# A change to a kernel

A Trainium2 kernel in Tile. Each change is traced through the code before it is run; then its result is given, and at the end why.

## The inputs

From the reference program:

~~~python
D_MODEL = 1024
BATCH = 1
SEQ = 512
DEPTH = 2
GRID_W = 64
CTX_LEN = 256
Q_BLOCK = 128
EPS = 1e-6
ROPE_BASE = 10000.0
H_A = 8
Q_LORA = 384
KV_LORA = 256
NOPE_A = 64
ROPE_A = 32
V_A = 64
H_B = 4
DH_B = 64
V_B = 2 * DH_B
D_FF = 2816
CONV_W = 3
QKV_B = H_B * 2 * DH_B
IN_W = Q_LORA + KV_LORA + ROPE_A + 3 * QKV_B + 2 * D_MODEL
N_EVEN = (DEPTH + 1) // 2
N_ODD = DEPTH // 2
POOL_WINDOWS = (2, 4, 8, 16)
POOL_GROUPS = 4
POOL_WIDTH = D_MODEL // 2
POOL_GDIM = POOL_WIDTH // POOL_GROUPS
SGU_GROUPS = 4
SGU_WIDTH = D_MODEL // 2
SGU_GDIM = SGU_WIDTH // SGU_GROUPS
SGU_CHUNK = 128
EVEN_IN = POOL_WIDTH + 2 * SGU_WIDTH
EVEN_MIX = POOL_WIDTH + SGU_WIDTH
NSA_HEADS = 8
NSA_KV_GROUPS = 2
NSA_HPG = NSA_HEADS // NSA_KV_GROUPS
NSA_HEAD_DIM = 64
NSA_WIDTH = NSA_HEADS * NSA_HEAD_DIM
NSA_KV_WIDTH = NSA_KV_GROUPS * NSA_HEAD_DIM
CMP_BLOCK = 32
CMP_STRIDE = 16
CMP_HIDDEN = 128
SEL_BLOCK = 64
SEL_TOPK = 16
WINDOW = 512
FORCE_SCORE = 1.0e4
ROPE_THETA = 500000.0
def setup_inputs(seed=0):
    out = dict(first_inputs(seed))
    for name, value in second_inputs(seed + 1).items():
        if name != "x":
            out[name + "_2"] = value
    return out
def setup_inputs(seed=0):
    import zlib
    import numpy as np
    out = dict(_drawn_inputs(seed))
    spreads = {}
    factors = {'g_mix': 8.0,
     'g_ffn': 3.745,
     'g_q': 8.0,
     'g_kv': 8.0,
     'lam_q1': 7.201,
     'lam_k1': 8.0,
     'lam_q2': 6.692,
     'lam_k2': 7.873,
     'g_sub': 8.0,
     'conv_b': 8.0,
     'ev_sgu_ln_b_2': 6.504,
     'od_cmp_k_pos_2': 8.0}
    for name, (base, spread) in spreads.items():
        noise = np.random.default_rng([zlib.crc32(name.encode()), seed]).standard_normal(out[name].shape)
        drawn = base * np.exp(spread * noise) if base else spread * noise
        out[name] = __import__('jax').numpy.asarray(drawn.astype(out[name].dtype))
    for name, factor in factors.items():
        out[name] = (out[name] * factor).astype(out[name].dtype)
    return out
~~~

## The kernel

This version passes the check below. Parts that the changes do not touch are left out, as marked.

~~~python
import contextlib
import itertools
import math
import numpy as np
import concourse.bass as bass
import concourse.tile as tile
from concourse import mybir
F32 = mybir.dt.float32
F32R = mybir.dt.float32r
I32 = mybir.dt.int32
BF16 = mybir.dt.bfloat16
AF = mybir.ActivationFunctionType
# ... lines 13 to 16 left out
D = 1024
KD = 8
T = 512
TC = 256
TJ = T + TC
L = 2
# ... lines 23 to 28 left out
COLS = {}
# ... lines 30 to 51 left out
def _units(w, ktiles, cols):
    a = w.reshape(-1, 128, w.shape[1])[ktiles][:, :, cols]
    return np.ascontiguousarray(a.transpose(1, 0, 2)).reshape(128, -1)
# ... lines 55 to 65 left out
        for m0 in range(0, KD, step):
            out.append(np.concatenate([_units(w, np.arange(k0, k0 + nk), np.arange(m * 128, m * 128 + 128))
                                       for m in range(m0, m0 + step)], axis=1))
    return out
def _rope_perm():
    r = np.arange(128)
    q, s, i = r // 32, (r % 32) // 16, r % 16
    return s * 64 + 16 * q + i
def _layout(inp):
    g = {k: np.asarray(v) for k, v in inp.items()}
    a = {}
    a["xT"] = np.ascontiguousarray(g["x"][0].T.reshape(KD, 128, T))
# ... lines 78 to 84 stand in the diff
        u = []
        o_ckv, o_kr, o_dq, o_dk, o_dv, o_ga, o_gb = 384, 640, 672, 1184, 1696, 2208, 3232
        ga, gb = _mtiles(w, np.arange(o_ga, o_gb)), _mtiles(w, np.arange(o_gb, o_gb + D))
        for m in range(KD):
            u += [ga[m], gb[m]]
        u += _wide(w, np.arange(o_dv, o_ga))
        dq, dk = _mtiles(w, np.arange(o_dq, o_dk)), _mtiles(w, np.arange(o_dk, o_dv))
        for h in range(H_B):
            u += [dq[h], dk[h]]
        u += _mtiles(w, np.arange(0, o_ckv)) + _mtiles(w, np.arange(o_ckv, o_kr))
        kr = np.arange(o_kr, o_dq)
        u += _mtiles(w, np.concatenate([np.arange(o_kr - 64, o_kr), kr, kr[_swap(32, 8)]]))
        w_in.append(np.stack(u))
        uq, ukv = g["w_uq"][l], g["w_ukv"][l]
        qu = []
        for p in range(4):
            parts = []
            for h in (2 * p, 2 * p + 1):
                b = h * 96
                r = np.arange(b + 64, b + 96)
                parts.append(_units(uq, np.arange(3), np.concatenate([np.arange(b, b + 96), r[_swap(32, 8)]])))
            kn = np.concatenate([np.arange(h * 128, h * 128 + 64) for h in (2 * p, 2 * p + 1)])
            parts.append(_units(ukv, np.arange(2), kn))
            qu.append(np.concatenate(parts, axis=1))
# ... lines 109 to 112 left out
        w_br.append(np.stack([np.concatenate([ba[m], bb[m]], axis=1) for m in range(KD)]))
# ... lines 114 to 117 left out
    for n, v in (("w_in", w_in), ("w_quk", w_quk), ("w_va", w_va), ("w_br", w_br), ("w_out", w_out),
                 ("w_up", w_up), ("w_down", w_down)):
        a[n] = np.stack(v)
    a["lam"] = np.ascontiguousarray(np.stack([g["lam_q1"], g["lam_q2"], g["lam_k1"], g["lam_k2"]], axis=1))
    w = g["ev_w_in_2"][0]
    a["ev_in"] = np.stack(_mtiles(w, np.arange(0, 1024)) + _wide(w, np.arange(1024, 1536)))
    a["ev_pool"] = np.ascontiguousarray(g["ev_pool_w_2"][0].transpose(1, 0, 2)).reshape(128, 512)
    a["sgu_wT"] = np.ascontiguousarray(g["ev_sgu_w_2"][0].transpose(2, 0, 1)).reshape(128, 512)
    a["sgu_bias"] = np.ascontiguousarray(g["ev_sgu_b_2"][0])
# ... lines 127 to 155 left out
    a["cmp_pos"] = np.ascontiguousarray(np.stack(
        [g[f"od_cmp_{n}_pos_2"][0].reshape(16, 128).T for n in ("k", "v")], axis=1)).reshape(128, 32)
    wo = g["od_w_out_2"][0]
    rows = np.concatenate([np.arange(h * 64, h * 64 + 64) for j in range(4) for h in (j, 4 + j)]
                          + [np.arange(512, 1024)])
    a["od_out"] = np.stack(_mtiles(wo[rows]))
    a["pos"] = np.ascontiguousarray(g["positions_2"].astype(np.int32))
    cols = np.zeros((128, NCOLS), np.float32)
    def put(name, v):
        c0, n = COLS[name]
        cols[:, c0:c0 + n] = v.reshape(n, 128).T
# ... lines 167 to 189 left out
def _constants():
    a = {}
    a["ident"] = np.eye(128, dtype=np.float32)
    t = np.arange(T)
    rows, colsp = (t // 64).astype(np.float32), (t % 64).astype(np.float32)
    def axial(dr):
        q = dr // 4
        f = (np.float32(10000.0) ** (-np.arange(q, dtype=np.float32) / np.float32(q))).astype(np.float32)
        ang = np.stack([(rows if d < 2 * q else colsp) * f[d % q] for d in range(dr)])
# ... lines 199 to 213 left out
    tq = np.arange(T).reshape(4, 128)
    ok = (n[None, None, :] * 16 + 31 <= tq[:, :, None]) & (n < 31)
    a["cmp_mask"] = np.where(ok, 0, -1.0e30).astype(np.float32).transpose(1, 0, 2).reshape(128, 128)
# ... lines 217 to 225 left out
    a["pool_inv"] = inv.reshape(128, 64)
    return a
class Build:
    def __init__(self, nc, tc, io, stop=None):
        self.nc, self.tc, self.io, self.stop = nc, tc, io, stop
    def col(self, name, j=0, n=1):
        c0, _ = COLS[name]
        return self.cols[:, c0 + j:c0 + j + n]
    def small(self, n=8):
        return self.sm.tile([128, n], F32, name="sm", tag=f"sm{n}", bufs=12)
    def weights(self, ap, n=1024, spare=False, pool=False, raw=None):
        nc = self.nc
        if raw is None:
            raw = self.wp.tile([128, 1024], F32, name="wraw", tag="raw", bufs=self.nw[0])
        nc.sync.dma_start(raw[:, :n], ap)
        if spare and self.joint:
            hi, lo = (self.p6.tile([128, 2 * TJ], F32R, name="wspare", tag="u6", bufs=self.n6) for _ in range(2))
        elif spare:
            hi, lo = (self.p4.tile([128, 2 * T], F32R, name="wspare", tag="u4", bufs=self.n4) for _ in range(2))
        else:
            hi = self.wp.tile([128, 1024], F32R, name="whi", tag="whi", bufs=self.nw[1])
            lo = self.wp.tile([128, 1024], F32R, name="wlo", tag="wlo", bufs=self.nw[1])
        with self.ahead_by(self.W["pri"][self.phase]):
            nc.scalar.activation(hi[:, :n], raw[:, :n], AF.Copy)
            (nc.gpsimd if pool else nc.vector).tensor_sub(lo[:, :n], raw[:, :n], hi[:, :n].bitcast(F32))
        return hi, lo
    def ahead_by(self, n):
        return self.tc.high_priority(offset=n) if n else contextlib.nullcontext()
    def split(self, dst, src, rows=slice(0, 128), c=slice(None), scale=None, srows=None):
# ... lines 255 to 263 left out
    def mm(self, out, w, x, wcols, xcols, first, last, wrows=slice(0, 128), xrows=slice(0, 128)):
# ... lines 265 to 295 left out
    def parts(self, u):
        return u[:, 0, :], u[:, 1, :]
    def psJ(self):
        return self.pp.tile([128, 1024], F32, name="psJ", tag="J", bufs=self.banks[0])
    def psM(self):
        return self.pp.tile([128, 512], F32, name="psM", tag="M", bufs=self.banks[1])
    @contextlib.contextmanager
    def psum(self, *banks):
        with self.tc.tile_pool(name="pp", bufs=1, space=PSUM) as pp:
# ... lines 305 to 324 left out
    def prods(self, units, K, cs, ks=range(KD), first=True, last=True):
        for i, k in enumerate(ks):
            x = self.parts(K[k])
            for pieces, w, w0 in units:
                wc = slice(w0 + k * 128, w0 + k * 128 + 128)
                for a, b in ((0, 0), (0, 1), (1, 0)):
                    for c in cs:
                        for ps, c0, c1 in pieces:
                            lo, hi = max(c.start, c0), min(c.stop, c1)
                            if lo < hi:
                                self.nc.tensor.matmul(ps[:, lo - c0:hi - c0], w[a][:, wc], x[b][:, lo:hi],
                                                      start=first and i == 0 and a == b,
                                                      stop=last and i == len(ks) - 1 and a == 1)
            yield
    @staticmethod
    def run_all(g):
        for _ in g:
            pass
    def beside(self, main, side):
        for _ in main:
            next(side, None)
        self.run_all(side)
    def first_units(self, src, banks):
        ahead, self.ahead = self.ahead, []
# ... lines 349 to 355 left out
    def finish(self, units, K, ks, segs, take, chain, pace, nxt=(), end=None):
        nxt = iter(nxt)
# ... lines 358 to 373 left out
    def square(self, st, x, c, last, scale=1.0):
# ... lines 375 to 381 left out
        first = c.start not in st["n"]
# ... lines 383 to 395 left out
    def spread(self, r, n):
        row = self.psM()
        self.rowcast(row, r, n)
        return row[:, :n * 128]
    def ada(self, l, order, conds, slot):
        nc = self.nc
        for i, j in enumerate(order):
            raw = slot()
# ... lines 404 to 407 left out
    def ada_block(self, l, j, cnd, raw, pool=False):
        nc = self.nc
        m = self.mod[cnd][l][:, j:j + 1]
        if pool:
            nc.gpsimd.tensor_mul(raw, raw, self.silu[cnd])
            nc.scalar.activation(raw, raw, AF.Copy, scale=0.5, accum_out=m)
        else:
            nc.vector.scalar_tensor_tensor(self.junk, raw, 0.5, self.silu[cnd], op0=ALU.mult, op1=ALU.mult, accum_out=m)
        nc.vector.tensor_add(m, m, self.col(f"b_ada{l}", j))
    def step(self, n=1):
        for _ in range(n):
# ... lines 419 to 424 left out
    def silus(self):
        new = lambda: self.p4.tile([128, 1024], F32, name="silu", tag="p4", bufs=self.n4)
        self.junk, self.silu = new(), [new(), new()]
        for cnd, s in enumerate(self.silu):
            for half in range(2):
                ps = self.psM()
                for k in range(4):
                    c = self.cc[:, 2, 2 * (4 * half + k) + cnd:2 * (4 * half + k) + cnd + 1]
                    self.nc.tensor.transpose(ps[:, k * 128:k * 128 + 128], c.to_broadcast([128, 128]), self.ident)
                self.nc.scalar.activation(s[:, half * T:half * T + T], ps, AF.Copy)
# ... lines 435 to 448 left out
    def lin(self, ps, w, H, n, nk=KD, w0=0, wm=128, rows=128):
# ... lines 450 to 458 left out
    def gates(self, l, H, n, pre, out, apart=0):
        nc = self.nc
        w = {}
        def fetch(i):
            if i < len(jobs):
                w[i] = self.weights(self.io["w_in"][l, jobs[i][0]])
        def part(i, j, pieces, get):
            t = self.t3()
            def done(c0, c1, ps):
                nc.scalar.activation(t[:, c0:c1], ps, AF.Tanh, scale=0.5)
                if len(out) == j:
                    out.append(self.dp.tile([128, TJ], F32, name="gate", tag="gate", bufs=2 * KD))
                if c1 == pieces[-1][1]:
                    nc.scalar.dma_start(out[j][:, pieces[0][0]:c1], t[:, pieces[0][0]:c1])
            if get is not None:
                done(0, T, get)
                yield
            else:
                fetch(i + 1)
                yield from self.project(w.pop(i), H, n, done, pieces=pieces)
        lat, ctx = (0, T), (T, TJ)
        lone = max(apart, len(pre))
# ... lines 481 to 506 left out
    def project(self, w, H, n, done, nk=KD, w0=0, pieces=((0, T), (T, TJ))):
# ... lines 508 to 569 left out
        for half, r in ((0, lo), (1, up)):
# ... lines 571 to 577 left out
        for half, r, o in ((0, lo, up), (1, up, lo)):
# ... lines 579 to 655 left out
    def b_norm(self, l, h, nq):
# ... lines 657 to 669 left out
        for c0, c1 in ((0, T), (T, TJ)):
            if c0 < nq:
                row = self.psM()
# ... lines 673 to 679 left out
    def a_inputs(self, l, H, nq):
        nc = self.nc
        raw, acc2 = [], self.t3()
# ... lines 683 to 707 left out
        row = self.psJ()
        self.rowcast(row, r, 6)
        ckv = []
        for m in range(2):
            nc.vector.scalar_tensor_tensor(raw[m], raw[m], self.col(f"g_kv{l}", m), row[:, :TJ], op0=ALU.mult,
                                           op1=ALU.mult)
            u = self.u6()
            self.split(u, raw[m])
            ckv.append(u)
        kb = [self.u6() for _ in range(4)]
        for k in kb:
            self.split(k, kr[64:96], rows=slice(64, 96))
# ... lines 720 to 722 left out
        ps = self.psM()
        self.colsum(ps, acc, nq // 128)
        rq = self.rsqrt(ps[:, :nq // 128], nq // 128, 1.0 / 384, EPS)
        qscale = self.small()
# ... lines 727 to 729 left out
    def a_cq(self, l, m, H, nq, cq, acc):
        nc = self.nc
        w = self.weights(self.io["w_in"][l, 28 + m])
        u, s = self.u6(), acc if m == 0 else self.t3()
        def done(c0, c1, ps):
            self.split(u, ps, c=slice(c0, c1), scale=self.col(f"g_q{l}", m))
# ... lines 736 to 740 left out
    def a_project(self, l, p, nq):
        nc, a = self.nc, self.a
        w = self.weights(self.io["w_quk"][l, p])
        def done(c0, c1, ps):
            for i in range(2):
                self.split(a["kb"][(2 * p + i) % 4], ps[i * 64:i * 64 + 64], rows=slice(0, 64), c=slice(c0, c1))
        yield from self.project(w, a["ckv"], TJ, done, nk=2, w0=768)
        for i in range(2):
            t, s, q = self.t3(), self.t3(), self.u6()
            def done(c0, c1, ps):
                if c0:
                    self.split(q, ps[:96], rows=slice(0, 96), c=slice(c0, c1))
# ... lines 753 to 756 left out
                self.split(q, t[:96, :T], rows=slice(0, 96), c=slice(0, T))
# ... lines 758 to 765 left out
    def a_scores(self, h, nq):
        nc, a = self.nc, self.a
        a["P"][h] = []
        for t in range(4):
            S = self.psJ()
            self.a_score(S, h, t * 128, self.LAT)
            c = self.small()
# ... lines 773 to 776 left out
            nc.scalar.activation(P, S[:, :TJ], AF.Exp, bias=c[:, 1:2], scale=qs, accum_out=c[:, 2:3])
# ... lines 778 to 781 left out
        if nq > T:
            S = self.psJ().rearrange("p (a b) -> p a b", a=2)
            for t in range(2):
                self.a_score(S[:, t], h, T + t * 128, self.CTX)
            c = self.small()
# ... lines 787 to 789 left out
            for t in range(2):
                nc.scalar.activation(P[:, t * TC:t * TC + TC], S[:, t, :TC], AF.Exp, bias=c[:, 2 + t:3 + t],
# ... lines 792 to 798 left out
    def a_values(self, h, V, nq):
# ... lines 800 to 806 left out
        def done(o, c0, c1):
            nc.scalar.activation(s[:64, c0:c1], o[64:128, :c1 - c0], AF.Copy)
            nc.vector.tensor_add(oa[r, c0:c1], o[0:64, :c1 - c0], s[:64, c0:c1])
        o = self.psM()
# ... lines 811 to 815 left out
        if nq > T:
            o = self.psM()
# ... lines 818 to 827 left out
    def weave(*gens):
        live = [[0, i, *g] for i, g in enumerate(gens)]
        got = [None] * len(gens)
        while live:
            x = min(live, key=lambda x: x[4][0] + (x[4][1] - x[4][0]) * (x[0] + 0.5) / x[3] if len(x) > 4 else (x[0] + 0.5) / x[3])
            try:
                next(x[2])
                x[0] += 1
            except StopIteration as e:
                got[x[1]] = e.value
                live.remove(x)
        return got
    @staticmethod
    def part(gen, n):
        yield from itertools.islice(gen, n)
    def attention(self, l, H, nq, gates, per):
        io, weave = self.io, self.weave
        self.phase = 1
        V = weave((self.values(lambda k2: self.weights(io["w_in"][l, 16 + k2]), KD, H, 1), 20))[0]
        self.b_setup(nq)
        weave((self.b_project(l, 0, H, nq), 34))
        W = self.W
        ns, nv = (11, 8) if nq > T else (9, 7)
        for h in range(H_B):
            todo = [(self.b_scores(l, h, nq), ns, W["bs"])]
            if h:
                todo.append((self.b_values(l, h - 1, V[h - 1], nq), nv, W["bv"]))
            if h > 1:
                todo.append((self.b_norm(l, h - 2, nq), 2, W["bn"]))
            if h + 1 < H_B:
                todo.append((self.b_project(l, h + 1, H, nq), 34 if nq > T else 26, W["bp"]))
            else:
                inputs = self.a_inputs(l, H, nq)
                n = 97 if nq > T else 73
                todo.append((self.part(inputs, W["ai"]), W["ai"], W["aw"]))
            todo.append((self.part(gates, per * W["g"][l][1 + h]), per * W["g"][l][1 + h], W["gw"]))
            weave(*[x for x in todo if x[1]])
        weave((self.b_values(l, H_B - 1, V[H_B - 1], nq), nv, W["bw"]), (inputs, n - W["ai"]),
              (self.b_norm(l, H_B - 2, nq), 2, W["bn"]))
        self.run_all(gates)
        self.phase = 2
        weave((self.a_project(l, 0, nq), 16), (self.b_norm(l, H_B - 1, nq), 2, W["bn"]))
        V = weave((self.values(lambda k2: self.weights(io["w_va"][l]), 2, self.a["ckv"], 2), 10))[0]
        ns, nv = (5, 8) if nq > T else (4, 8)
        for h in range(H_A):
            todo = [(self.a_scores(h, nq), ns, W["as"])]
            if h:
                todo.append((self.a_values(h - 1, V[(h - 1) // 2], nq), nv, W["av"]))
            if h % 2 == 1 and h + 1 < H_A:
                todo.append((self.a_project(l, (h + 1) // 2, nq), 16 if nq > T else 10, W["ap"]))
            weave(*todo)
        OB = [b["o"] for b in self.b]
        merge_b = weave((self.merge_b(l, OB, nq), 5), (self.a_values(H_A - 1, V[3], nq), nv))[0]
# ... lines 881 to 887 stand in the diff
            t = self.tt()
            self.nc.sync.dma_start(t[:, :n], d[:, :n])
            u = self.uu()
            self.split(u, t[:, :n], c=slice(0, n))
            out.append(u)
        return out
    def merge_b(self, l, OB, n):
        ob = self.fetch_heads(OB, n)
        w = [self.weights(self.io["w_br"][l, m]) for m in range(2)]
        if n > T:
            pb = [self.out(n) for _ in range(2)]
        else:
            j = self.psJ()
            pb = [[(j[:, i * T:i * T + T], 0, T)] for i in range(2)]
        yield
        yield from self.prods([(pb[i], w[i], 512) for i in range(2)], ob, [slice(0, n)], range(4))
        return ob, w, pb
    def merge(self, l, OA, G, n, ob, w2, pb2, xsrc, segs, chain, nxt):
        nc, io = self.nc, self.io
# ... lines 907 to 909 left out
        M = []
        def gated(m, pa, pb):
# ... lines 912 to 914 left out
            for g, pieces in ((gb, pb), (ga, pa)):
                for ps, c0, c1 in pieces:
                    nc.vector.scalar_tensor_tensor(g[:, c0:c1], g[:, c0:c1], 1.0, ps, op0=ALU.add, op1=ALU.mult)
# ... lines 918 to 921 left out
        pa2 = [self.out(n, True) for _ in range(2)]
        self.run_all(self.prods([(pa2[i], w2[i], 0) for i in range(2)], oa, full, range(4)))
        for m in range(2):
            gated(m, pa2[m], pb2[m])
        for m in range(2, KD):
            w = self.weights(io["w_br"][l, m])
            pa, pb = self.out(n, m % 2), self.out(n, m % 2)
            self.run_all(self.prods([(pb, w, 512)], ob, full, range(4)))
            self.run_all(self.prods([(pa, w, 0)], oa, full, range(4)))
            gated(m, pa, pb)
        X, st = [], self.stat()
        def take(m, ps, c, last):
            nc.vector.scalar_tensor_tensor(X[m][:, c], ps, self.mod[c.start >= T][l][:, 16 + m:17 + m], X[m][:, c],
                                           op0=ALU.mult, op1=ALU.add)
            self.square(st, X[m][:, c], c, last)
        def unit(m):
# ... lines 938 to 940 left out
            return self.weights(io["w_out"][l, m])
# ... lines 942 to 948 left out
        self.run_all(self.prods([(pieces[m], w[m], 0) for m in range(2)], M, full))
        for m in range(2):
            whole(m, pieces[m])
        for m in range(2, 5):
            w = unit(m)
            p = self.out(n, m % 2)
            self.run_all(self.prods([(p, w, 0)], M, full))
            whole(m, p)
        self.finish([(m, unit(m), 0) for m in range(5, KD)], M, range(KD), segs, take, chain(X, st), 4, nxt)
        return X
    def mod_chain(self, l, X, st, gain, sc, sh, H):
        nc = self.nc
        def chain(c):
            if not H:
                H.extend(self.uu() for _ in range(KD))
            mod = self.mod[c.start >= T][l]
            ps, n = self.sums(st, c)
            r = self.rsqrt(ps, n, 1.0 / D, EPS)
            a = self.small()
            nc.vector.scalar_tensor_tensor(a, mod[:, sc * 8:sc * 8 + 8], 1.0, self.col(f"{gain}{l}", 0, 8), op0=ALU.add,
# ... lines 969 to 971 left out
            row = self.spread(r, n)
            for m in range(KD):
                t, u = self.tt(), H[m]
                nc.vector.scalar_tensor_tensor(t[:, c], X[m][:, c], a[:, m:m + 1], row, op0=ALU.mult, op1=ALU.mult)
                shc = mod[:, sh * 8 + m:sh * 8 + m + 1]
                nc.scalar.activation(u[:, 0, c], t[:, c], AF.Identity, bias=shc)
                nc.vector.scalar_tensor_tensor(u[:, 1, c], t[:, c], shc, u[:, 0, c].bitcast(F32), op0=ALU.add,
                                               op1=ALU.subtract)
                yield
        return chain
    def conv_ffn(self, l, H, X, n, segs, segs2, take, chain, nxt, end=None):
        nc, io = self.nc, self.io
        full = [slice(0, n)]
        def conv(c, pieces):
            t = self.tt()
            for ps, c0, c1 in pieces:
                nc.scalar.activation(t[:, c0:c1], ps, AF.Identity, bias=self.col(f"conv_b{l}", c),
                                     scale=self.col(f"conv_w1{l}", c))
                nc.vector.scalar_tensor_tensor(t[:, c0 + 1:c1], ps[:, :-1], self.col(f"conv_w0{l}", c),
                                               t[:, c0 + 1:c1], op0=ALU.mult, op1=ALU.add)
                nc.vector.scalar_tensor_tensor(t[:, c0:c1 - 1], ps[:, 1:], self.col(f"conv_w2{l}", c),
                                               t[:, c0:c1 - 1], op0=ALU.mult, op1=ALU.add)
# ... lines 994 to 996 left out
        first = self.first_units([io["w_up"][l, i] for i in range(len(banks))], banks)
        self.start(first, H, segs)
        unit = 0
        for k0, nk in BLOCKS:
            hid = []
            for j in range(k0, k0 + nk):
                ts = []
                for half in range(2):
                    if first:
                        pieces = first.pop(0)[0]
                    else:
                        w = self.weights(io["w_up"][l, 2 * j + half])
                        self.step(2)
                        pieces = self.out(n, half)
                        self.run_all(self.prods([(pieces, w, 0)], H, full))
                    ts.append(conv(j + half * NFF, pieces))
# ... lines 1013 to 1015 left out
                nc.vector.scalar_tensor_tensor(s[:, :n], s[:, :n], 1.0, ta[:, :n], op0=ALU.add, op1=ALU.mult)
# ... lines 1017 to 1022 left out
            for m0 in range(0, 0 if tail else KD, step):
                w = self.weights(io["w_down"][l, unit])
                unit += 1
                for i0 in range(0, step, 2):
                    outs = [(self.out(n, i), w, (i0 + i) * nk * 128) for i in range(2)]
                    self.run_all(self.prods(outs, hid, full, range(nk)))
                    for i in range(2):
                        m = m0 + i0 + i
                        for ps, c0, c1 in outs[i][0]:
                            nc.vector.scalar_tensor_tensor(X[m][:, c0:c1], ps, self.mod[c0 >= T][l][:, 40 + m:41 + m],
                                                           X[m][:, c0:c1], op0=ALU.mult, op1=ALU.add)
        self.finish(self.halves(io["w_down"][l], unit), hid, range(4), segs2, take, chain, 2, nxt, end)
    def halves(self, src, unit):
        w = [self.weights(src[unit + i], spare=i == 3) for i in range(4)]
        return [(2 * i + h, w[i], 512 * h) for i in range(4) for h in range(2)]
    def lambdas(self):
        nc = self.nc
        self.nlam, self.gsub = [], []
        for l in range(L):
            t = self.t3()
            nc.sync.dma_start(t[:, :256], self.io["lam"][l:l + 1].rearrange("o a b -> o (a b)").to_broadcast([128, 256]))
            c = self.cp.tile([128, 8], F32, name=f"lam{l}")
            nc.vector.tensor_mul(t[:, 256:384], t[:, 0:128], t[:, 128:256])
            nc.vector.reduce_sum(c[:, 0:2], t[:, 256:384].rearrange("p (a b) -> p a b", a=2), axis=AX.X)
            nc.scalar.activation(c[:, 2:4], c[:, 0:2], AF.Exp)
            li = 0.8 - 0.6 * math.exp(-0.3 * l)
            nc.vector.tensor_sub(c[:, 4:5], c[:, 3:4], c[:, 2:3])
            nc.vector.tensor_scalar(c[:, 5:6], c[:, 4:5], -li, None, op0=ALU.add)
            nc.vector.tensor_scalar(c[:, 6:7], self.col(f"g_sub{l}"), 1.0 - li, None, op0=ALU.mult)
            self.nlam.append(c[:, 5:6])
            self.gsub.append(c[:, 6:7])
    def first_block(self):
        nc, tc, io = self.nc, self.tc, self.io
        self.phase = 0
        cc = self.cc = self.cp.tile([128, 3, 2 * KD], F32, name="ccol")
# ... lines 1058 to 1064 stand in the diff
        def raw6():
            return self.p6.tile([128, 2 * TJ], F32, name="araw", tag="u6", bufs=self.n6)[:, :1024]
# ... lines 1067 to 1083 stand in the diff
                        nc.tensor.matmul(ps[:4, c], parts[:, k].rearrange("p a c -> p (a c)"), w[a][:, c],
                                         start=k + a == 0, stop=k + a == KD)
# ... lines 1086 to 1148 stand in the diff
            if l == 0:
                pass
            else:
                xs = []
                for m in range(KD):
                    d = self.dp.tile([128, T], F32, name="xs", tag="xs", bufs=KD)
                    nc.gpsimd.dma_start(d, X[m][:, :T])
                    xs.append(d)
                pre = self.first_units([io["w_in"][l, i] for i in range(3)], [[(self.psM(), 0, T)] for _ in range(3)])
                self.start(pre, H, [lat])
            G, done, per = [], self.W["g"][l][0], 16 if n > T else 8
# ... lines 1160 to 1166 stand in the diff
                gates = self.gates(l, H, n, pre, G)
                done = 3 + (done - 3) * 8
            self.weave((self.part(gates, done), done), (self.side_steps(), 33))
            if l == 0:
                for name in ("rope_bc", "rope_bs", "rope_a"):
                    nc.sync.dma_start(getattr(self, name), io[name])
                self.lambdas()
            OA, OB, merge_b = self.attention(l, H, n, gates, per)
            if l == L - 1:
                self.second_pools()
                merge_b = self.fetch_heads(OB, n), *merge_b[1:]
            def xsrc(m, x):
                if l == 0:
                    nc.sync.dma_start(x[:, :T], io["xT"][m])
                    nc.sync.dma_start(x[:, T:], io["ctxT"][m])
# ... lines 1182 to 1184 left out
            def norm(X, st):
                return self.mod_chain(l, X, st, "g_ffn", 4, 3, H)
            segs = [ctx, lat] if l == 0 else [A, B]
            X = self.merge(l, OA, G, n, *merge_b, xsrc, segs, norm, [io["w_up"][l, i] for i in range((1, 3)[l])])
            if l == 0:
                self.silus()
                self.side = itertools.chain(self.ada(1, sixths(1, 0), (0, 1), raw),
                                            self.ada(1, sixths(2, 4, 3, 5), (0,), raw))
                st = self.stat()
                Hn = []
                def take(m, ps, c, last):
                    nc.vector.scalar_tensor_tensor(X[m][:, c], ps, self.mod[c.start >= T][l][:, 40 + m:41 + m],
                                                   X[m][:, c], op0=ALU.mult, op1=ALU.add)
                    self.square(st, X[m][:, c], c, last)
                self.conv_ffn(l, H, X, n, segs, [lat, ctx], take, self.mod_chain(1, X, st, "g_mix", 1, 0, Hn),
                              [io["w_in"][1, i] for i in range(2)])
# ... lines 1201 to 1204 left out
            else:
                S = self.entry(X)
                def take(m, ps, c, last):
                    nc.vector.scalar_tensor_tensor(X[m][:, c], ps, self.mod[0][l][:, 40 + m:41 + m],
                                                   X[m][:, c], op0=ALU.mult, op1=ALU.add)
# ... lines 1210 to 1220 left out
        return self.pp.tile([128, T], F32, name="ps", tag="ps", bufs=8)
    def state(self):
        return {"H": [self.u4() for _ in range(KD)], "row": self.t2(),
                "rc": self.sm.tile([128, 4], F32, name="rc", tag="rc", bufs=2)}
    def entry(self, X):
        nc = self.nc
        S, st, st2 = self.state(), self.stat(), self.stat()
        H, rc = S["H"], S["rc"]
        def take(m, c, last):
            self.split(H[m], X[m][:, c], c=c, scale=self.g_entry[:, m:m + 1])
            self.square(st, X[m][:, c], c, last)
            self.square(st2, X[m][:, c], c, last, scale=self.col("g_final", m))
        def chain(c):
            ps, n = self.sums(st, c)
            r = self.rsqrt(ps, n, 1.0 / D, EPS)
            ps, n = self.sums(st2, c)
            v, r2 = self.small(), self.small()
            nc.vector.tensor_mul(v[:, :n], r, r)
            nc.vector.tensor_mul(v[:, :n], v[:, :n], ps)
            self.rsqrt(v[:, :n], n, 1.0 / D, EPS, r2[:, :n])
# ... lines 1241 to 1244 left out
            nc.scalar.activation(S["row"][:, c], self.spread(rc[:, t0:t0 + n], n), AF.Copy)
            row = self.spread(r, n)
            for m in range(KD):
                nc.vector.scalar_tensor_tensor(X[m][:, c], X[m][:, c], self.col("g_final", m), row, op0=ALU.mult,
# ... lines 1249 to 1252 left out
    def border(self, X, M, st, post, pre):
        nc = self.nc
        S = self.state() if pre else {}
        stx = self.stat() if pre else None
        def chain(c):
            ps, n = self.sums(st, c)
            r = self.rsqrt(ps, n, 1.0 / D, EPS)
            yield
            yield
            row = self.spread(r, n)
            for m in range(KD):
                nc.vector.scalar_tensor_tensor(M[m][:, c], M[m][:, c], self.col(post, m), row, op0=ALU.mult, op1=ALU.mult)
                nc.vector.tensor_add(X[m][:, c], X[m][:, c], M[m][:, c])
                if pre:
                    self.split(S["H"][m], X[m][:, c], c=c, scale=self.col(pre, m))
# ... lines 1268 to 1271 left out
        def end():
            ps, n = self.sums(stx, slice(0, T))
            self.rsqrt(ps, n, 1.0 / D, EPS, S["rc"][:, :n])
            yield
            yield
            nc.scalar.activation(S["row"], self.spread(S["rc"], n), AF.Copy)
        S["chain"], S["end"] = chain, end if pre else None
# ... lines 1279 to 1281 left out
    def unit2(self, w, K, w0=0, nk=KD, ps=None):
        ps = self.bank() if ps is None else ps
        self.run_all(self.prods([([(ps, 0, T)], w, w0)], K, self.ALL, range(nk)))
        return ps
    def wide2(self, get, H, n, outs, per=2):
        for k in range(KD):
            if k % per == 0:
                w = get(k // per)
            x = self.parts(H[k])
# ... lines 1291 to 1294 left out
    def out_proj(self, name, Y, X, post, pre, nxt, order=range(KD), first=None):
        nc = self.nc
        self.phase = 10
        M, st = {}, self.stat()
        def take(m, ps, c, last):
            if m not in M:
                M[m] = self.t2()
            nc.scalar.activation(M[m][:, c], ps, AF.Copy)
# ... lines 1303 to 1306 left out
        fresh = first is None
        first = first or [(self.bank(), self.weights(self.io[name][m])) for m in range(3)]
        w = {3: self.weights(self.io[name][3], spare=True)}
        self.run_all(self.prods([([(ps, 0, T)], w, 0) for ps, w in first], Y, self.ALL, order, fresh))
        for m in range(4, KD):
            w[m] = self.weights(self.io[name][m], spare=m == KD - 1)
        for m in range(3):
            whole(m, first[m][0])
        whole(3, self.unit2(w[3], Y))
        S = self.border(X, M, st, post, pre)
        self.finish([(m, w[m], 0) for m in range(4, KD)], Y, range(KD), self.HALVES, take, S["chain"], 3, nxt, S["end"])
        return S
    def gelu2(self, t, src):
# ... lines 1320 to 1325 left out
        nc.vector.scalar_tensor_tensor(s, s, 1 / 0.044715, src, op0=ALU.add, op1=ALU.mult)
        nc.scalar.activation(s, s, AF.Tanh, scale=0.044715 * c)
        nc.vector.scalar_tensor_tensor(t, s, 1.0, src, op0=ALU.add, op1=ALU.mult)
    def swiglu(self, l, S, X, post, pre, nxt, beside=iter(())):
        nc, io = self.nc, self.io
        H, row = S["H"], S["row"]
        self.phase = 6
        M, st = [self.t2() for _ in range(KD)], self.stat()
        first = self.first_units([io["ffn_gu"][l, i] for i in range(5)], self.banks5())
# ... lines 1335 to 1371 left out
    def even_mixer(self, S, X, post, pre, nxt):
        nc, io = self.nc, self.io
        H, row, rc = S["H"], S["row"], S["rc"]
        self.phase = 7
        first = self.first_units([io["ev_in"][i] for i in range(5)], self.banks5())
        self.start(first, H, self.HALVES)
        consts = self.p4.tile([128, 2, T], F32, name="sgu", tag="u4", bufs=self.n4)
        bias, wraw = consts[:, 0], consts[:, 1]
# ... lines 1380 to 1385 left out
        for pieces, _, _ in first:
# ... lines 1387 to 1444 left out
        for k, _ in enumerate(self.wide2(lambda k: self.weights(io["ev_in"][8 + k]), H, 512, pv)):
# ... lines 1446 to 1526 left out
        nc, io = self.nc, self.io
# ... lines 1528 to 1543 left out
        for half in range(2):
# ... lines 1545 to 1549 left out
        for half in range(2):
# ... lines 1551 to 1567 left out
    def nsa_keys(self, t):
        nc = self.nc
        K = [self.u4() for _ in range(2)]
# ... lines 1571 to 1577 left out
    def nsa_inputs(self, S, q0):
        nc, io = self.nc, self.io
        H, row, rc = S["H"], S["row"], S["rc"]
# ... lines 1581 to 1601 left out
        yield from self.wide2(vv, H, 280, pv, per=3)
# ... lines 1603 to 1606 left out
        for t in range(4):
            sc = rc[:, t:t + 1]
# ... lines 1609 to 1626 left out
        nc, io = self.nc, self.io
# ... lines 1628 to 1722 left out
        tiles = [(br, kt, min(kt * 128, 256)) for br in range(2) for kt in range(4)]
# ... lines 1724 to 1752 left out
        H, rc = S["H"], S["rc"]
# ... lines 1754 to 1762 left out
    def ret_project(self, h, S):
        nc, io = self.nc, self.io
        H, row = S["H"], S["row"]
# ... lines 1766 to 1779 left out
    def ret_attend(self, h, done):
        nc, io = self.nc, self.io
# ... lines 1782 to 1805 left out
        of = self.t2()
        nc.scalar.activation(of, o, AF.Copy)
        mean = self.psM()
        nc.tensor.matmul(mean, self.avg, of, start=True, stop=True)
# ... lines 1810 to 1818 left out
        row = self.spread(r, 4)
# ... lines 1820 to 1823 left out
    def odd_mixer(self, S, X, post, pre, nxt):
        nc, io, weave = self.nc, self.io, self.weave
        H, row = S["H"], S["row"]
        self.phase = 8
        first = self.first_units([io["od_in"][i] for i in range(5)], self.banks5())
        self.start(first, H, self.HALVES)
        first = [x[0][0][0] for x in first]
# ... lines 1831 to 1864 left out
        W = self.W
# ... lines 1866 to 1884 left out
        X = [self.t2() for _ in range(KD)]
        K = [None] * KD
        def fetch(i):
            t = self.t2()
            nc.sync.dma_start(t, spilled[i])
            K[i] = self.u4()
            self.split(K[i], t, scale=0.5 if i >= 4 else None)
# ... lines 1892 to 1895 left out
        weave((self.prods([([(ps, 0, T)], w, 0) for ps, w in units], K, self.ALL, (4, 5, 6, 7, 0, 1, 2), True, False), 7),
              (self.nsa_values(order[-1], keep), 10))
# ... lines 1898 to 1903 left out
        nc, io = self.nc, self.io
# ... lines 1905 to 1910 left out
        X, S = self.odd_mixer(S, X, "ln_mix_post1", "ln_ffn_pre1", [io["ffn_gu"][1, i] for i in range(3)])
# ... lines 1912 to 1916 left out
        nc, tc, io = self.nc, self.tc, self.io
# ... lines 1918 to 1935 left out
    def consts(self):
        nc, io = self.nc, self.io
# ... lines 1938 to 1942 left out
        self.ident = load("ident", [128, 128])
# ... lines 1944 to 1948 left out
        self.mod = [[self.cp.tile([128, 48], F32, name=f"mod{c}{l}") for l in range(L)] for c in range(2)]
        self.g_entry = self.cp.tile([128, 8], F32, name="g_entry")
        nc.vector.tensor_mul(self.g_entry, self.col("g_final", 0, 8), self.col("ln_mix_pre0", 0, 8))
    def run(self):
        nc, tc, io = self.nc, self.tc, self.io
        with tc.tile_pool(name="cp", bufs=1) as cp, tc.tile_pool(name="sm", bufs=1) as sm, \
                tc.tile_pool(name="dp", bufs=1, space=DRAM) as dp, \
                tc.tile_pool(name="wp", bufs=1) as wp:
# ... lines 1957 to 1980 left out
    io, feed = {}, {}
    for name, a in arrays.items():
        feed[f"in_{name}_dram"] = a
        io[name] = nc.dram_tensor(f"in_{name}_dram", list(a.shape), mybir.dt.from_np(a.dtype), kind="ExternalInput").ap()
# ... lines 1985 to 1990 left out
~~~

## The check

Each version is built for the chip and then run in the instruction-level simulator with its race detector on. The run must end, and the outputs must be finite and agree with the reference within bounds. A version can fail by a data race, a semaphore race, a deadlock, NaN or inf, wrong values, a read of memory that it has not written, or a refusal by the build. The simulator fills memory that was never written with NaN and refuses most reads of bytes that still belong to an earlier tile. Tile gives a tile its slot at its first write; tiles of one tag take their slots in the order in which the code first writes them, while other ready work may be reordered; a deadlock over slots is found when the kernel is built.

## Change 1, to the kernel above

~~~diff
--- before.py
+++ after.py
@@ -78,7 +78,8 @@
     a["ctxT"] = np.ascontiguousarray(g["ctx"][0].T.reshape(KD, 128, TC))
     a["ccol"] = np.ascontiguousarray(np.stack([g["c"][0], g["c_ctx"]]).reshape(2, KD, 128).transpose(2, 1, 0)).reshape(128, 2 * KD)
     a["w_ada"] = np.ascontiguousarray(g["w_ada"].transpose(0, 2, 1).reshape(L, 48, 128, D))
-    a["w_sh"] = np.ascontiguousarray(g["w_ada"][0][:, :D].reshape(KD, 128, D))
+    w = g["w_ada"][0][:, :2 * D].reshape(KD, 128, 2, 2, T)
+    a["w_mod"] = np.ascontiguousarray(w.transpose(3, 0, 1, 2, 4)).reshape(2, KD, 128, 2 * T)
     w_in, w_quk, w_va, w_br, w_out, w_up, w_down = [], [], [], [], [], [], []
     for l in range(L):
         w = g["w_in"][l]
@@ -881,7 +882,7 @@
         return self.a["o"], OB, merge_b
     W = {"bs": (0, 0.9), "bv": (0.1, 0.8), "bp": (0.1, 0.9), "bn": (0.1, 0.6), "g": ((16, 0, 0, 0, 0), (3, 4, 3, 3, 3)), "gw": (0, 1), "ap0": 6, "ada": 0, "ai": 60, "aw": (0.2, 1), "bw": (0.1, 1), "as": (0, 0.8),
          "av": (0.1, 1), "ap": (0, 0.8), "rp": (27, 14, 13, 14, 13, 14, 13, 0, 0), "ra": (8, 5, 8, 5, 8, 5, 8, 5),
-         "bl": (0.3, 1), "lag": 4, "sc": (), "sf": 6, "nxt": 2, "pri": (0, 0, 0, 0, 0, 0, 0, 0, 120, 0, 0), "ns": (0, 0.8), "nv": (0.1, 1), "raw": (0, 1), "rpw": (0, 1)}
+         "bl": (0.3, 1), "lag": 4, "mp": (), "nxt": 2, "pri": (0, 0, 0, 0, 0, 0, 0, 0, 120, 0, 0), "ns": (0, 0.8), "nv": (0.1, 1), "raw": (0, 1), "rpw": (0, 1)}
     def fetch_heads(self, src, n):
         out = []
         for d in src:
@@ -1058,7 +1059,6 @@
         nc.sync.dma_start(cc[:, 0], io["ccol"])
         nc.scalar.activation(cc[:, 1], cc[:, 0], AF.Tanh, scale=0.5)
         nc.vector.scalar_tensor_tensor(cc[:, 2], cc[:, 1], 1.0, cc[:, 0], op0=ALU.add, op1=ALU.mult)
-        self.silus()
         X = [self.t3() for _ in range(KD)]
         def raw():
             return self.wp.tile([128, 1024], F32, name="araw", tag="raw", bufs=self.nw[0])
@@ -1067,17 +1067,17 @@
         def sixths(*which):
             return [s * 8 + j for s in which for j in range(8)]
         H = [self.u6() for _ in range(KD)]
-        shift = self.sm.tile([128, KD, 2], F32, name="shift", tag="shift", bufs=1)
-        raws, norm, pre = {}, {}, []
+        mods = self.cp.tile([128, 2, KD, 2], F32, name="mods")
+        parts = self.cp.tile([128, KD, 2, 2], F32R, name="cparts")
+        c2 = cc[:, 2].rearrange("p (k c) -> p k c", c=2)
+        nc.scalar.activation(parts[:, :, 0], c2, AF.Copy)
+        nc.vector.tensor_sub(parts[:, :, 1], c2, parts[:, :, 0].bitcast(F32))
+        norm, pre = {}, []
         W = self.W
-        def shifts():
+        def modulation(half):
             ps = self.psJ()
-            parts = self.cp.tile([128, KD, 2, 2], F32R, name="cparts")
-            c2 = cc[:, 2].rearrange("p (k c) -> p k c", c=2)
-            nc.scalar.activation(parts[:, :, 0], c2, AF.Copy)
-            nc.vector.tensor_sub(parts[:, :, 1], c2, parts[:, :, 0].bitcast(F32))
             for k in range(KD):
-                w = self.weights(io["w_sh"][k], raw=raw6())
+                w = self.weights(io["w_mod"][half, k], raw=raw6(), pool=(half, k) in W["mp"])
                 for a in range(2):
                     for i in range(2):
                         c = slice(i * T, i * T + T)
@@ -1086,63 +1086,54 @@
             rows = self.p4.tile([128, 1024], F32, name="rows", tag="p4", bufs=self.n4)
             nc.scalar.activation(rows[:4], ps[:4], AF.Copy)
             col = self.psM()
-            for m in range(KD):
-                nc.tensor.transpose(col[:, 4 * m:4 * m + 4], rows[:4, m * 128:m * 128 + 128], self.ident[:4, :4])
-            v = col[:, :32].rearrange("p (m a c) -> p m a c", a=2, c=2)
-            b = self.col("b_ada0", 0, 8).unsqueeze(2).to_broadcast([128, 8, 2])
-            nc.vector.scalar_tensor_tensor(shift, v[:, :, 0], 0.5, b, op0=ALU.mult, op1=ALU.add)
-            nc.vector.scalar_tensor_tensor(shift, v[:, :, 1], 0.5, shift, op0=ALU.mult, op1=ALU.add)
-        def fetch(i):
-            if i < 2 * KD:
-                raws[i] = raw6()
-                nc.sync.dma_start(raws[i], io["w_ada"][0, 8 + i % KD])
-        def first(i):
-            cnd, m = divmod(i, KD)
-            self.ada_block(0, 8 + m, cnd, raws[i], cnd == 0 and m in W["sc"])
+            for j in range(8):
+                nc.tensor.transpose(col[:, 4 * j:4 * j + 4], rows[:4, j * 128:j * 128 + 128], self.ident[:4, :4])
+            v = col[:, :32].rearrange("p (s m a c) -> p s m a c", s=2, m=4, a=2)
+            ms = slice(half * 4, half * 4 + 4)
+            out = mods[:, :, ms]
+            b = self.col("b_ada0", 0, 16).rearrange("p (s m) -> p s m", s=2)[:, :, ms]
+            g = self.col("g_mix0", 0, 8)[:, ms].unsqueeze(2).to_broadcast([128, 4, 2])
+            for i in range(2):
+                nc.vector.scalar_tensor_tensor(out[:, i], v[:, i, :, 0], 0.5, b[:, i].unsqueeze(2).to_broadcast([128, 4, 2]),
+                                               op0=ALU.mult, op1=ALU.add)
+            nc.vector.scalar_tensor_tensor(out, v[:, :, :, 1], 0.5, out, op0=ALU.mult, op1=ALU.add)
+            nc.vector.scalar_tensor_tensor(out[:, 1], out[:, 1], 1.0, g, op0=ALU.add, op1=ALU.mult)
         def stats(cnd):
             c = (slice(0, T), slice(T, TJ))[cnd]
             n = c.stop - c.start
             r = self.rstd_cols(X, c, n)
             row = self.psM()
             self.rowcast(row, r, n // 128)
-            norm[cnd] = c, n, row, self.small()
+            norm[cnd] = c, n, row
         def second(i):
             cnd, m = divmod(i, KD)
-            c, n, row, a = norm[cnd]
+            c, n, row = norm[cnd]
             u, t = H[m], self.t3()
-            nc.vector.scalar_tensor_tensor(a[:, m:m + 1], self.mod[cnd][0][:, 8 + m:9 + m], 1.0,
-                                           self.col("g_mix0", m), op0=ALU.add, op1=ALU.mult)
-            nc.vector.scalar_tensor_tensor(t[:, :n], X[m][:, c], a[:, m:m + 1], row[:, :n], op0=ALU.mult, op1=ALU.mult)
-            shc = shift[:, m, cnd:cnd + 1]
-            nc.scalar.activation(u[:, 0, c], t[:, :n], AF.Identity, bias=shc)
-            nc.vector.scalar_tensor_tensor(u[:, 1, c], t[:, :n], shc, u[:, 0, c].bitcast(F32),
-                                           op0=ALU.add, op1=ALU.subtract)
-        def lead(i0):
-            for i in range(i0, i0 + KD):
-                first(i)
-                if i == 3:
-                    for k in range(KD):
-                        nc.sync.dma_start(X[k][:, T:], io["ctxT"][k])
-                fetch(i + W["sf"])
-                if i == 7:
-                    stats(1)
-                if i > i0:
-                    second(i - 1)
-                    yield
-            second(i0 + KD - 1)
-            yield
+            sh, a = (mods[:, i, m, cnd:cnd + 1] for i in range(2))
+            nc.vector.scalar_tensor_tensor(t[:, :n], X[m][:, c], a, row[:, :n], op0=ALU.mult, op1=ALU.mult)
+            nc.scalar.activation(u[:, 0, c], t[:, :n], AF.Identity, bias=sh)
+            nc.vector.scalar_tensor_tensor(u[:, 1, c], t[:, :n], sh, u[:, 0, c].bitcast(F32), op0=ALU.add,
+                                           op1=ALU.subtract)
+        def lead(cnd):
+            for m in range(KD):
+                second(cnd * KD + m)
+                if cnd == 0 and m == 3:
+                    modulation(1)
+                yield
+            if cnd == 0:
+                stats(1)
+                self.silus()
         for m in range(KD):
             nc.sync.dma_start(X[m][:, :T], io["xT"][m])
         stats(0)
-        shifts()
-        for i in range(W["sf"]):
-            fetch(i)
-            if 0 < i < 4:
-                pre.append(([(self.psM(), 0, T)], self.weights(io["w_in"][0, i - 1], pool=True), 0))
+        modulation(0)
+        for i in range(3):
+            pre.append(([(self.psM(), 0, T)], self.weights(io["w_in"][0, i], spare=i < 2, pool=True), 0))
+        for k in range(KD):
+            nc.sync.dma_start(X[k][:, T:], io["ctxT"][k])
         ahead = lead(0)
         next(ahead)
-        for _ in self.prods(pre, H, [slice(0, T)]):
-            next(ahead, None)
+        self.beside(self.prods(pre, H, [slice(0, T)]), ahead)
         lat, ctx, A, B = slice(0, T), slice(T, TJ), slice(0, TC), slice(TC, T)
         for l in range(L):
             n = TJ if l == 0 else T
@@ -1160,7 +1151,7 @@
             if l == 0:
                 gates = self.gates(l, H, n, pre, G, self.W["ap0"])
                 lone = self.W["ap0"] - 3
-                self.weave((self.part(gates, 3 + 8 * lone), 8 * lone), (lead(KD), 8))
+                self.weave((self.part(gates, 3 + 8 * lone), 8 * lone), (lead(1), 8))
                 done = done * 16 + 3 + lone - 3 - 16 * lone
                 self.side = self.ada(0, sixths(2, 4, 3, 5), (0, 1), raw6)
             else:
~~~

### Trace

1. Hunks in order.
- `_layout`: `w_sh` [8,128,1024] becomes `w_mod` [2,8,128,1024].
- `W`: `"sc"` and `"sf"` go, `"mp": ()` comes.
- `first_block` start: the early `self.silus()` (tag `p4`, `psM`) goes.
- `mods` [128,2,8,2] and `cparts` move into pool `cp`; `shift` and `raws` go.
- `shifts()` becomes `modulation(half)`: one `psJ`, eight `raw6` tiles (tag `u6`), `rows` (tag `p4`), one `psM` named `col`.
- `fetch`, `first` and per-block `ada_block` go; `stats` drops its `small`; `second` reads `mods`.
- `lead(cnd)` now calls `modulation(1)` after `second(3)`, then `stats(1)` and `silus()` at its end.
- Top level: `modulation(0)`, three `pre` units (two with `spare`), ctx loads, `self.beside(...)`.
- Gates: `lead(KD)` becomes `lead(1)`.

2. Does the host array match? `g["w_ada"][0][:, :2 * D].reshape(KD, 128, 2, 2, T)` splits a column as s*1024 + half*512 + t. `transpose(3, 0, 1, 2, 4)` gives (half, k, p, s, t), hence 1024 columns holding s=0 (shift) then s=1 (scale). `io["w_mod"][half, k]` is [128,1024]. Column block j of 128 is s*4+m, and the output block is s*8 + half*4 + m. `v` is read as `(s m a c)` over 2*4*2*2 = 32 columns, which matches `4 * j`. `b_ada0` columns 0..15 rearranged to (s,m) and cut by `ms` agree. The values are right.

3. Are the combining operands legal? `out[:, i]` is [128,4,2], `v[:, i, :, 0]` is [128,4,2], and the bias is broadcast to the same shape. The second instruction uses `out` [128,2,4,2] and `v[:, :, :, 1]` [128,2,4,2]. Each has one PSUM tensor input, and the Trainium skill's "PSUM — Partial Sum Buffer" allows VectorE at most one. The low-part sum is added with no second bias. Closed.

4. Who writes `mods` before `second` reads it? `modulation(0)` writes m = 0..3 for both s and both cnd. `second(0..3)` reads m = 0..3. `modulation(1)` writes m = 4..7 and is traced right after `second(3)`, before `second(4)`. For cnd = 1 everything is written. No unwritten read.

5. Silu order: `ada` with `raw6` is built after `lead(0)` has run, and `silus()` is called inside `lead(0)` after `stats(1)`. `beside` exhausts its side with `self.run_all(side)`, so `self.silu` exists before any `side_steps`. `ada_block` for blocks 0..15 of layer 0 is no longer run, so those columns of `self.mod[..][0]` are not written. Printed readers of layer 0 are `mod_chain(..., "g_ffn", 4, 3, H)` (sixths 4, 3), merge (16+m, sixth 2) and the ffn (40+m, sixth 5). `sixths(2, 4, 3, 5)` covers those. Closed.

6. `u6` use: `H` takes 8, the two spare units take 4, and `raw6` rotates in the rest. `n6` is in left-out lines. The raw tiles of `modulation(0)` are free after their splits. For `modulation(1)`, any slot beyond 12 suffices. The attention needs more `u6` than that is not derivable from the print, so this stays open and undecided.

7. PSUM tag `M` needs a count of live tiles. Trace of first writes in code order:
- `stats(0)`: any temporary in `rstd_cols` is finished before `row`; then `row = self.psM()` (row0). Its readers are `second(0)` through `second(7)`, through `row[:, :n]`.
- `modulation(0)`: `col` is written by the transposes, read by three vector instructions, then freed.
- `next(ahead)`: `second(0)`.
- `prods`, k=0: matmuls write the three `pre` tiles. Each is live until its last matmul at k=7 and a later read by `gates`.
- Side: `second(1)`; k=1, `second(2)`; k=2, `second(3)`, then `modulation(1)`, whose `col = self.psM()` is a fifth tile.
So at `col`'s first write row0, pre0, pre1 and pre2 are live: four held and a fifth asked for.

8. How many `M` slots are there? `self.banks[1]` is set in left-out lines, so the printed code must bound it. PSUM has 8 banks; a `psJ` [128,1024] fp32 takes 2 and a `psM` takes 1. In `merge` for layer 0, n = 768. `merge_b` makes `pb = [self.out(n) for _ in range(2)]`, and `merge` makes `pa2 = [self.out(n, True) for _ in range(2)]`, while `gated(m, pa2[m], pb2[m])` keeps the `pb` pair alive. Each `out` covers 768 fp32 columns, which is more than one bank. If each takes 2 banks, four live outputs are all 8 banks. The flag alternates two kinds in pairs: two `J` (4 banks) and two pairs of `M` (4 banks). That gives `J` = 2 and `M` = 4. The body of `out` is left out, so this is an inference, though a tight one.

9. Could the pool be different during `lead`? `psum` is a context manager, but the whole printed body of `first_block` from `self.phase = 0` through the `merge` call sits without a `with self.psum`. The only pool change shown is `self.second_pools()`, guarded by `if l == L - 1`. So layer 0's `merge` and `lead(0)` appear to share one setting.

10. With four slots, can any be freed before `col`?
- row0: its last reader is `second(7)`. `second(4)` to `second(7)` read `mods[:, i, m, cnd:cnd + 1]` for m = 4..7, written only by `modulation(1)`'s vector instructions, which read `col`.
- pre0..2: their accumulation needs `H[4]` to `H[7]`, written by `second(4)` to `second(7)`.
So `col` waits for row0 or a `pre`, and each of those waits for `col`. The cycle is closed.

11. Does reordering break it? Tiles of one tag are first written in code order, and the k=0 matmuls of `pre` stand before `modulation(1)`. `col` cannot overtake them. Other ready work cannot help, since nothing outside the cycle holds a slot.

12. Did the old code avoid this with the same four? There `shifts()` ran whole before any `pre` write, and its `col` was freed. The fifth tile was the ctx statistics of `stats(1)` at i == 7. `second(6)` and `second(7)` needed only row0, `shift` and `self.mod`, not the ctx row, so row0 could be released and the fifth tile then placed. That passes with four slots, which is consistent with step 8. The new code makes the fifth tile a producer for row0's own last readers.

13. Remaining places: `psJ` for `modulation(1)` has a slot in any case, since `modulation(0)`'s is freed by its copy into `rows`. `stats(1)` comes after `second(7)`, so it would have row0's slot. `weights(..., raw=raw6(), pool=False)` keeps GpSimd away from PSUM. All harmless.

14. Weighing: indices, operands and initial writes hold. The slot cycle on tag `M` is met on every schedule if `M` has four slots, as the four live outputs of `merge` imply. The remaining doubt is the left-out bank setting and the body of `out`. The forecast is a deadlock over slots, found when the kernel is built.

Verdict before the run: it deadlocks (chance of passing: 14 in 100).

### Result

The version deadlocked.

~~~text
DeadlockException: Deadlock detected!
Tile whi_628 (needed by I-630, InstActivation from kernel.py::250) is waiting for a slot of tag 'whi' (without tag= or offset=, a tile's tag is its name) of pool 'wp' (bufs=3); all of that tag's slots are held by whi_283, whi_558, whi_581.
Tile psM_421 (needed by I-422, InstMatmult from kernel.py::1090) is waiting for a slot of tag 'M' of pool 'pp' (bufs=4); all of that tag's slots are held by psM_165, psM_266, psM_273, psM_280.
Tile wraw_748 (needed by I-749, InstDMACopy from kernel.py::241) is waiting for a slot of tag 'raw' of pool 'wp' (bufs=3); all of that tag's slots are held by wraw_626, wraw_669, wraw_712.
If the tiles on a line above must be live at the same time, raise bufs= for their tag or give some of them another tag.
  line 1977, in kernel: with tile.TileContext(nc) as tc:
~~~

## Trying a fix

Steps 7 and 10 found it. psM_421 is the col of modulation(1), wanted by I-422 at line 1090. The four M slots hold psM_165, the latent row, and psM_266, psM_273 and psM_280, the pre tiles. The whi and raw waits likely follow. col needs another tag.

~~~diff
--- before.py
+++ after.py
@@ -1086,5 +1086,5 @@
             rows = self.p4.tile([128, 1024], F32, name="rows", tag="p4", bufs=self.n4)
             nc.scalar.activation(rows[:4], ps[:4], AF.Copy)
-            col = self.psM()
+            col = self.psJ()
             for j in range(8):
                 nc.tensor.transpose(col[:, 4 * j:4 * j + 4], rows[:4, j * 128:j * 128 + 128], self.ident[:4, :4])
~~~

The copy into rows releases the J tile ps before col is written, so even one J slot suffices. Then modulation(1) feeds second(4) to second(7), which release the row. The transposes fit the first bank of a J tile. The new risk is silus() behind the context row: its M tiles must wait for a pre tile, which gates reads without silu. Left-out t3 and p4 counts remain a smaller doubt. Chance of passing: 83 in 100.

The patched version passed the check.

The run confirms that the cycle on `M` is gone, though not on a chip. The patch cures it, but moves the `col` of `modulation(0)` to `J` too, where only the later call needs it; both now take a slot sized for 1024 columns to hold 32. "col needs another tag" is too strict: calling `modulation(1)` before the first `pre` matmul would break this cycle too.

## Why change 1 failed

The deciding rule is that a tag's tiles are first written in code order, so `col` cannot go ahead of the `pre` tiles written at k=0, and a slot comes free only after its holder's last reader. Before the change, `shifts()` was traced whole before any `pre` write, so its `col` needed nothing that a later tile held.

On a chip. The build stops while the instructions are being ordered, so no program exists and nothing reaches a chip.

The trace in hindsight. The cause was right; steps 7 and 10 decided it. False details:
- Step 1: "`mods` [128,2,8,2] and `cparts` move into pool `cp`": `cparts` was already `self.cp.tile`; `mods` is new.
- Step 5: "blocks 0..15 of layer 0 is no longer run": the old `first` ran only blocks 8 to 15 (`8 + m`).
- Step 12: "needed only row0, `shift` and `self.mod`": `second` also read `X[m]` and `g_mix0`.
- Step 13: "`weights(..., raw=raw6(), pool=False)` keeps GpSimd away from PSUM": in `weights`, the subtraction reads `raw` and `hi` and writes `lo`, all SBUF tiles, so it touches no PSUM with either flag.

Step 8 inferred four `M` slots from a left-out `out`; the message confirms four, but not two for `J`. Step 9 also guessed at left-out lines. Step 6's `u6` doubt did not stop the patched version.

To carry over. When a producer that takes a tile of some tag is moved to where other tiles of that tag are live, count them at the producer's first write. If they fill every slot, check whether at least one holder can be released without the producer's result; if none can, the build deadlocks.
